# A change to a kernel

A Trainium2 kernel in raw Bass. Each change is traced through the code before it is run; then its result is given, and at the end why.

## The inputs

From the reference program:

~~~python
D_MODEL = 1024
BATCH = 1
SEQ = 512
DEPTH = 1
DEC_BATCH = 8
DEC_SEQ = 4
PAST_LEN = 4096
PAGE_SIZE = 128
SC_DIM = D_MODEL
SC_CONV_W = 3
SSD_EXPAND = 2
SSD_INNER = SSD_EXPAND * D_MODEL
SSD_HEADDIM = 64
SSD_HEADS = SSD_INNER // SSD_HEADDIM
SSD_GROUPS = 4
SSD_STATE = 128
SSD_CONV_W = 4
SSD_CONV_DIM = SSD_INNER + 2 * SSD_GROUPS * SSD_STATE
SSD_CHUNK = 128
MEM_LEN = 256
MEM_HEADS = 4
MEM_HEAD_DIM = D_MODEL // MEM_HEADS
MEM_DIM = MEM_HEADS * MEM_HEAD_DIM
N_BRANCHES = 3
IN_SIZES = (SC_DIM, SC_DIM, SC_DIM, SSD_INNER, SSD_CONV_DIM, SSD_HEADS, MEM_DIM, N_BRANCHES * D_MODEL)
IN_PROJ_DIM = 3 * SC_DIM + SSD_INNER + SSD_CONV_DIM + SSD_HEADS + MEM_DIM + N_BRANCHES * D_MODEL
N_EXP_GROUPS = 4
EXP_PER_GROUP = 8
N_EXPERTS = N_EXP_GROUPS * EXP_PER_GROUP
EXP_TOPK = 2
EXP_FF = 512
MOE_BLOCK = 128
ALPHA = (2 * DEPTH) ** 0.25
BETA = (8 * DEPTH) ** -0.25
LN_EPS = 1e-5
RMS_EPS = 1e-6
kernel_name = "hybrid_sconv_ssd_memxattn_hiermoe_deepnorm_step"
~~~

## The kernel

This version passes the check below. Parts that the changes do not touch are left out, as marked.

~~~python
from contextlib import ExitStack, contextmanager
import concourse.bass as bass
from concourse import mybir
F32 = mybir.dt.float32
F32R = mybir.dt.float32r
I32 = mybir.dt.int32
U32 = mybir.dt.uint32
ALU = mybir.AluOpType
ACT = mybir.ActivationFunctionType
AX = mybir.AxisListType
ds = bass.ds
P = 128
D = 1024
KT = D // P
SEQ, NSEQ, LS = 512, 8, 4
SAMP = NSEQ * LS
T = SEQ + SAMP
HT = T // 2
TT = -(-T // P)
TPAD = TT * P
INNER, HEADS, HD, GROUPS, NS = 2048, 32, 64, 4, 128
HG = HEADS // GROUPS
GT = HG * HD // P
# ... lines 24 to 27 left out
NG, EPG, NE, FF = 4, 8, 32, 512
# ... lines 29 to 32 left out
TMP = 576
# ... lines 34 to 39 left out
QS = 32
NQ = P // QS
QD = D // NQ
FQ = FF // NQ
FIXED, FCAP = 3, 2
CAPS = (6,) + (4,) + (3,) * 6 + (2,) * 9 + (1,) * 12
ORDER = tuple(int(c) for c in "21312312141231216121321321321")
assert sorted(ORDER) == sorted(CAPS) and FIXED + len(CAPS) == NE
# ... lines 48 to 53 stand in the diff
SKIP = 2048
C_ID, C_TRI, C_STRI, C_SUF, C_ONE = 0, 128, 256, 384, 512
C_STRIS, C_SUFS, C_BM, C_IOTA, C_PRE, C_TOK, C_G = 640, 672, 704, 712, 744, 776, 786
C_QUAD, C_SKIP, C_PART, C_KEYC, C_CAP, C_START, C_VAL, C_MEAN = 790, 791, 792, 793, 794, 795, 798, 800
CW = 928
class Count:
    def __init__(self, eng, sem):
        self.eng, self.sem, self.n, self.shift = eng, sem, 0, 0
    def done(self, ins):
        ins.then_inc(self.sem, 1)
        self.n += 1
        return ins
    def sync(self):
        self.eng.wait_ge(self.sem, self.n + self.shift)
# ... lines 68 to 75 left out
def build(nc, A):
    with ExitStack() as ctx:
        at = [nc.sbuf_base + 31 & ~31]
        def place(name, shape, dt=F32, base=None):
            size = 4
            for s in shape[1:]:
                size *= s
            size = size + 31 & ~31
            where = at[0] if base is None else base
            if base is None:
                at[0] += size
            assert where + size <= nc.sbuf_usable_end, (name, where + size - nc.sbuf_usable_end)
            return nc.alloc_sbuf_tensor_at(name, shape, dt, offset=where)
        def region(nbytes):
            where = at[0]
            at[0] += nbytes
# ... lines 92 to 94 left out
        ps = ctx.enter_context(nc.psum_tensor("ps", [P, 8, 512], F32))
        cst = place("cst", [P, CW])
        st_at = at[0]
# ... lines 98 to 110 left out
        moe_base = at[0]
        r_x = region(2 * KT * T * 4)
        xh = place("xh", [P, KT, T], F32R, r_x)
        xl = place("xl", [P, KT, T], F32R, r_x + KT * T * 4)
        tmp_at = at[0]
# ... lines 116 to 123 left out
        r_v = at[0]
        at[0] += KT * T * 4
# ... lines 126 to 164 left out
        at[0] = s0 + 20480
# ... lines 166 to 168 left out
        cv = place("cv", [P, 2, TMP], F32, r_v + 3072)
        rst = place("rst", [P, GROUPS, T], F32, tmp_at)
# ... lines 171 to 179 left out
        kvx = place("kvx", [P, 4, 2 * D], F32, r_x)
        PTs = place("PTs", [P, 2, MH, SAMP], F32, r_t + 36864)
        q = place("q", [P, KT, T], F32, r_v)
        PT = [place("PT0", [P, 2, SEQ], F32, r_t + 32768), place("PT1", [P, 2, SEQ], F32, tmp_at)]
        prob = place("prob", [P, 2, MEM], F32, tmp_at + 4096)
        Pm = place("Pm", [P, 2, 2, MH, SAMP], F32, tmp_at + 6144)
        otok = place("otok", [P, MHD], F32, tmp_at + 8192)
        Qm = place("Qm", [P, 2, KT, SAMP], F32, st_at + 1024)
        stat = place("stat", [P, 4, CHUNKS * MH + 1], F32, st_at)
        oh = place("oh", [P, KT, T], F32R, r_v)
# ... lines 190 to 193 left out
        x1 = place("x1", [P, TT, D], F32, r_x)
        lnw = place("lnw", [P, 2, D], F32, r_v)
        lnw2 = place("lnw2", [P, 2, D], F32, r_t + 8192)
        lstat = place("lstat", [P, TT, 2, 6], F32, r_x + 20480)
        lmv = place("lmv", [P, TT, 2], F32, r_x + 20736)
        lsd = place("lsd", [P, TT], F32, r_x + 20800)
        lrs = place("lrs", [P, TT], F32, r_x + 20832)
        wr = place("wr", [P, KT, NG + NE], F32, r_x + 20864)
        br = place("br", [P, NG + NE], F32, r_x + 22016)
        x1T = place("x1T", [P, 2, KT, P], F32, tmp_at)
        ra = r_x + 22176
        def small_tile(name, shape, dt=F32):
            nonlocal ra
            size = 4
            for d_ in shape[1:]:
                size *= d_
            ra += (size + 31) & ~31
            return place(name, shape, dt, ra - ((size + 31) & ~31))
        lg = small_tile("lg", [P, TT, NG + NE])
        gm, gs, gkm, m1, m2, km = (small_tile(n_, [P, TT]) for n_ in ("gm", "gs", "gkm", "m1", "m2", "km"))
        gkey, og, gex = (small_tile(n_, [P, TT, NG]) for n_ in ("gkey", "og", "gex"))
        mle, key, Msel = (small_tile(n_, [P, TT, NE]) for n_ in ("mle", "key", "Msel"))
        o12, key2 = small_tile("o12", [P, 2, TT, NE]), small_tile("key2", [P, 2, TT, NE])
        o1, o2 = o12[:, 0], o12[:, 1]
        before = small_tile("before", [P, TT + 1, NE])
        run = [small_tile(f"run{i}", [P, NE // 2 + NE]) for i in range(2)]
# ... lines 220 to 225 stand in the diff
        slotf, blkf, rowf = (small_tile(n_, [P, 2, TT]) for n_ in ("slotf", "blkf", "rowf"))
        sloti, blki = (small_tile(n_, [P, 2, TT], I32) for n_ in ("sloti", "blki"))
        obm, obe = place("obm", [P, NOV, NE], F32, tmp_at + 5632), small_tile("obe", [P, NOV])
        eidm, eidf = small_tile("eidm", [P, NE]), small_tile("eidf", [P, 1])
        ovt, eidt = small_tile("ovt", [P, NOV + 1], I32), small_tile("eidt", [P, 1], I32)
        vidx, gidx, pairi = (small_tile(n_, [P, NBLK], I32) for n_ in ("vidx", "gidx", "pairi"))
        curg, curs = small_tile("curg", [P, 4], I32), small_tile("curs", [P, 2], I32)
        assert ra <= r_x + 2 * 4 * KT * T, ra - r_x
        ar0 = tmp_at + 4 * RING * TMP
        w_at = ([r_hi, ar0 + 4 * RING * SLAB, r_t], [ar0, r_m, r_v])
# ... lines 236 to 241 stand in the diff
        sg = place("sg", [P, FQ], F32, e0 + 6144)
        hbuf = place("hbuf", [P, FQ], F32, e0 + 6656)
# ... lines 244 to 250 stand in the diff
        x_in = [sem(f"x_in{i}") for i in range(4)]
        raw_in = [sem(f"raw_in{i}") for i in range(RING)]
        w_hi = sem("w_hi")
        w_lo = sem("w_lo")
        w_free = sem("w_free")
        evac = sem("evac")
        tmp_free = sem("tmp_free")
        dve_c, pool_c = sem("dve_c"), sem("pool_c")
# ... lines 259 to 271 left out
        names = ("z_prod sq_done ss_done rms_mm rst yn_ready yh_done yl_done prod ah_done al_done spill a_vc_in mem_vc_in mem_hi mem_lo kv_a mkT_mm mkT_v "
                 "kv_st kvb_in0 kvb_in1 kvb_in2 sc_mm sm_neg sm_exp sm_p pt_mm pt_a o_mm o_hi o_lo s_own g_done kvb_used "
                 "mg_t mg_a mg_v xt_in ln_in o_bank o_tile xpre ln_sd ln_add x1_st tr_mm tr_a lg_mm r1_v r1_a r2_v rank_mm in_v "
                 "tab_mm slot_v gi_v xT_mm xT_v gu_mm sil h_v hT_mm hT_v dn_mm y_v srt_v srt_mm "
                 "g_in0 g_in1 g_in2 g_in3 sc_out0 sc_out1 cur cur_ov fin_in0 fin_in1 fin_in2 fin_in3 gate_v gd_a f_mm f_v f_a f_sd f_p f_st ov_p on").split()
        Z = {n_: sem("z_" + n_) for n_ in names}
# ... lines 278 to 280 left out
        for name, slabs, units in (("X", N_X, 24), ("S", N_S, 32), ("Z", N_Z, 16), ("B", N_B, 16), ("A", N_A, 16),
# ... lines 282 to 284 left out
        ident = cst[:, C_ID:C_ID + P]
        tri = cst[:, C_TRI:C_TRI + P]
        ones = cst[:, C_ONE:C_ONE + P]
        mean = cst[:, C_MEAN:C_MEAN + P]
        def ix(b, i=None, k=0):
            return b if i is None else i * k + b
        def fills(b, i=None, k=0):
            return 16 * (b // RING + 1) if i is None else i * (16 * k // RING) + 16 * (b // RING + 1)
# ... lines 293 to 299 left out
        def _(sp_):
            def load(b, i=None, k=0):
                sp_.wait_ge(w_lo, ix(b + 1, i, k))
                src = A["slabs"][b] if i is None else A["slabs"][ds(ix(b, i, k), 1)].rearrange("o p n -> p (o n)")
                sp_.dma_start(raw[:, b % RING], src).then_inc(raw_in[b % RING], 16)
            def load_x(c):
                sp_.dma_start(xraw[:, 2 * c:2 * c + 2], A["xT"][:, 2 * c:2 * c + 2]).then_inc(x_in[c], 16)
# ... lines 307 to 319 left out
            sp_.dma_start(cst[:], A["cst"]).then_inc(in_sem["cst"], 16)
# ... lines 321 to 449 left out
            sp_.dma_start(riota[:].rearrange("p a b -> p (a b)"), A["riota"].partition_broadcast(P)).then_inc(Z["ln_in"], 16)
            def fetch1(n_, e=None):
                if n_ >= 3:
                    sp_.wait_ge(Z["gu_mm"], sum(b_ <= n_ - 3 for b_ in BLOCKS))
                for half in range(2):
                    at_, col = w1_at[n_ % 3] + half * (W1S // 2), slice(half * (W1S // 2), (half + 1) * (W1S // 2))
                    src = A["w1"][n_][:, col] if e is None else A["w1"][ds(e, 1), :, col].rearrange("o p n -> p (o n)")
                    sp_.dma_start(arena[:, at_:at_ + W1S // 2], src).then_inc(w1_in[n_ % 3][half], 16)
            def fetch2(n_, e=None):
                if n_ >= 3:
                    sp_.wait_ge(Z["dn_mm"], sum(b_ <= n_ - 3 for b_ in BLOCKS))
                src = A["w2"][n_] if e is None else A["w2"][ds(e, 1)].rearrange("o p n -> p (o n)")
# ... lines 462 to 466 left out
            def store_x1(t):
                sp_.wait_ge(Z["ln_add"], t + 1)
                n_ = min(T, t * P + P) - t * P
                sp_.dma_start(A["x1d"].rearrange("(t c) d -> t (c d)", c=NQ)[t * P:t * P + n_], x1[0:n_, t]).then_inc(Z["x1_st"], 16)
# ... lines 471 to 478 left out
            sp_.wait_ge(Z["slot_v"], 1)
            for n_ in range(FIXED, NE):
                pos = PLACE[n_ - FIXED]
                e = sp_.value_load(eidt[pos:pos + 1, 0:1], min_val=0, max_val=NE - 1)
                fetch1(n_, e)
                fetch2(n_, e)
# ... lines 485 to 490 stand in the diff
                    e = sp_.value_load(ovt[0:1, ds(ob + 1, 1)], min_val=0, max_val=NE - 1)
                    sp_.wait_ge(Z["gu_mm"], ix(NB0, ob, 1))
                    for half in range(2):
                        at_, col = w1_at[0] + half * (W1S // 2), slice(half * (W1S // 2), (half + 1) * (W1S // 2))
                        sp_.dma_start(arena[:, at_:at_ + W1S // 2], A["w1"][ds(e, 1), :, col].rearrange("o p n -> p (o n)")
                                      ).then_inc(w1_in[0][half], 16)
                    sp_.wait_ge(Z["dn_mm"], ix(NB0, ob, 1))
# ... lines 498 to 501 left out
            for t in range(TT):
# ... lines 503 to 505 left out
                sp_.dma_start(yld[0:n_, t], rows(A["ybuf"].rearrange("(t k) d -> t (k d)", k=2 * NQ), t)
# ... lines 507 to 515 left out
        def _(pe):
            pe.sem_inc(w_free, RING)
            def slab_unit(b, ub, sh, sl, i=None, k=0, ku=0, first=True, last=True, koff=0):
                pe.wait_ge(w_lo, ix(b + RING + 1, i, k))
                if first:
                    pe.wait_ge(evac, ix(ub + 1, i, ku))
                s = b % RING
                for kk in range(KT):
                    col = slice(kk * P, kk * P + P)
                    for m, (w, x) in enumerate(((wh, sh), (wh, sl), (wl, sh))):
                        for half in range(2):
                            r = nc.tensor.matmul(ps[:, 2 * (ub % 2) + half, 0:HT], w[:, s, col],
                                                 x[:, koff + kk, half * HT:half * HT + HT],
                                                 start=first and kk == 0 and m == 0,
# ... lines 530 to 562 left out
            pe.wait_ge(in_sem["cst"], 16)
# ... lines 564 to 831 left out
            for d in range(2):
                r = nc.tensor.transpose(ps[:, 5, d * P:d * P + P], otok[:, d * P:d * P + P], ident)
# ... lines 834 to 863 left out
            def turn_tile(t):
# ... lines 865 to 867 left out
                for k in range(KT):
                    r = nc.tensor.transpose(ps[:, 2 + 2 * (t % 2) + k // 4, (k % 4) * P:(k % 4) * P + P], x1[:, t, k * P:k * P + P],
                                            ident)
# ... lines 871 to 894 left out
            pe.wait_ge(Z["r2_v"], 1)
            stri = cst[:, C_STRI:C_STRI + P]
            flat = lambda ap: ap.rearrange("p t e -> p (t e)")
            nc.tensor.matmul(ps[:, 0, 0:TT * NE], stri, flat(Msel[:]), start=True, stop=False)
            pe.wait_ge(Z["r2_v"], 2)
# ... lines 900 to 922 stand in the diff
                k = 1 if ob is not None else 0
                b_ = 0 if ob is not None else BLOCKS[n_]
                pe.wait_ge(Z["xT_v"], ix(n_ + 2, ob, k))
                pe.wait_ge(Z["h_v"], ix(n_ + 1, ob, k))
                for kk in range(KT):
                    if kk % (KT // 2) == 0:
                        pe.wait_ge(w1_in[b_ % 3][kk // (KT // 2)], 16 * (b_ // 3 + 1) if ob is None else ix(16 * (W1_USES + 1), ob, 16))
                    for c in range(NQ):
                        at_ = w1_at[b_ % 3] + kk * D + c * 2 * FQ
                        r = nc.tensor.matmul(ps[QS * c:QS * c + QS, 2, 0:2 * FQ], xT[:, s, kk % 2, kk // 2 * QS:kk // 2 * QS + QS],
                                             arena[:, at_:at_ + 2 * FQ], start=kk == 0, stop=kk == KT - 1)
                r.then_inc(Z["gu_mm"], 1)
            def turn_h(n_, i=None, k=0):
                pe.wait_ge(Z["h_v"], ix(n_ + 2, i, k))
                pe.wait_ge(Z["hT_v"], ix(n_ + 1, i, k))
                nc.tensor.transpose(ps[:, 4, 0:P], hbuf[:], ident).then_inc(Z["hT_mm"], 1)
            def down(n_, ob=None):
                k = 1 if ob is not None else 0
                b_ = 0 if ob is not None else BLOCKS[n_]
                pe.wait_ge(Z["hT_v"], ix(n_ + 2, ob, k))
                pe.wait_ge(Z["y_v"], ix(n_ + 1, ob, k))
                pe.wait_ge(w2_in[b_ % 3], 16 * (b_ // 3 + 1) if ob is None else ix(16 * (W2_USES + 1), ob, 16))
                for c in range(NQ):
                    for q_ in range(NQ):
                        at_ = w2_at[b_ % 3] + c * D + q_ * QD
                        r = nc.tensor.matmul(ps[QS * q_:QS * q_ + QS, 5, 0:QD], hTb[:, QS * c:QS * c + QS],
                                             arena[:, at_:at_ + QD], start=c == 0, stop=c == NQ - 1)
                r.then_inc(Z["dn_mm"], 1)
# ... lines 951 to 956 stand in the diff
                if n_ + 1 < NB0:
                    turn_x(n_ + 1, (n_ + 1) % 4)
# ... lines 959 to 965 stand in the diff
                    turn_x(NB0, 1, ob, 1, ix(16 * (NB0 // 4 + 1), ob, 16))
                    gate_up(NB0, 1, ob)
                    turn_h(NB0, ob, 1)
                    down(NB0, ob)
            def own_part(t):
# ... lines 971 to 992 left out
        def _(act):
            act.sem_inc(evac, 2)
            def split(b, i=None, k=0):
                act.wait_ge(raw_in[b % RING], fills(b, i, k))
                act.wait_ge(w_free, ix(b + 1, i, k))
                nc.scalar.activation(wh[:, b % RING], raw[:, b % RING], ACT.Copy).then_inc(w_hi, 1)
# ... lines 999 to 1006 left out
            def high_x(c):
                act.wait_ge(x_in[c], 16)
                nc.scalar.activation(xh[:, 2 * c:2 * c + 2], xraw[:, 2 * c:2 * c + 2, 0:T], ACT.Copy).then_inc(x_hi, 1)
# ... lines 1010 to 1014 left out
            def conv_in(m, dst, first, i=None):
                u = first + m
                take(u, u, i, 4, 4)
                slot, pr = tmp[:, m % RING], pair(m)
                nc.scalar.activation(slot[:, 3:3 + HT], pr[:, 0], ACT.Copy)
                nc.scalar.activation(slot[:, 3 + HT:3 + SEQ], pr[:, 1, 0:SEQ - HT], ACT.Copy)
                nc.scalar.activation(prompt_sample(slot, 3)[1][:, :, :], by_seq(pr[:, 1, SEQ - HT:HT]), ACT.Copy).then_inc(evac, 1)
                split(u + 2, i, 4)
                act.wait_ge(tmp_free, ix(u + 5, i, 4))
                row = cv[:, m % 2]
                out = dst[:, m] if i is None else dst[:, ds(ix(m, i, 4), 1)].rearrange("p o t -> p (o t)")
                nc.scalar.activation(out[:, 0:SEQ], row[:, 0:SEQ], ACT.Silu)
                nc.scalar.activation(by_seq(out[:, SEQ:T]),
                                     row[:, SEQ + 3:SEQ + 3 + NSEQ * 7].rearrange("p (b l) -> p b l", l=7)[:, :, 0:LS],
# ... lines 1029 to 1032 left out
            nc.scalar.activation(dpart[:].rearrange("p (h t) -> p h t", h=2), ps[:, 4:6, 0:HT], ACT.Copy).then_inc(dt_a, 1)
# ... lines 1034 to 1069 left out
            def evacuate_s(r, k):
# ... lines 1071 to 1077 left out
                else:
                    act.wait_ge(w_free, b + RING + 1)
                    nc.scalar.activation(q[:, 2 * k + r - 6].rearrange("p (h t) -> p h t", h=2), pair(u), ACT.Copy).then_inc(evac, 1)
# ... lines 1081 to 1090 left out
            for it in range(STEPS):
                b, k, r = S0["S"] + 2 * it, it // 4, 2 * (it % 4)
                act.wait_ge(pe_a, it + 1)
                nc.scalar.activation(btok[:], ps[:, 6, 0:P], ACT.Copy).then_inc(btok_ready, 1)
# ... lines 1095 to 1124 left out
            def high_y(j):
                act.wait_ge(Z["yn_ready"], j + 1)
                nc.scalar.activation(yh[:, j], xs[:, j], ACT.Copy).then_inc(Z["yh_done"], 1)
# ... lines 1128 to 1156 left out
            for m in range(N_A):
# ... lines 1158 to 1160 left out
                if m == 7:
                    act.wait_ge(Z["mem_vc_in"], 16)
                    nc.scalar.activation(mmh[:], memraw[:], ACT.Copy).then_inc(Z["mem_hi"], 1)
# ... lines 1164 to 1184 left out
            def turned(it, out):
                act.wait_ge(Z["pt_mm"], it + 1)
                nc.scalar.activation(out, ps[:, 6, 0:2 * P].rearrange("p (m t) -> p m t", m=2), ACT.Copy).then_inc(Z["pt_a"], 1)
            def high_o(n_):
                act.wait_ge(Z["o_mm"], n_ + 1)
                nc.scalar.activation(oh[:, n_, 0:SEQ], ps[:, 7, :], ACT.Copy).then_inc(Z["o_hi"], 1)
            softmax(0, ps[:, 4, 0:MEM])
            softmax(1, ps[:, 5, 0:MEM])
            for k in range(KT):
# ... lines 1194 to 1196 left out
                nc.scalar.activation(gM[:, k].rearrange("p (h t) -> p h t", h=2), pair(u), ACT.Copy).then_inc(evac, 1)
# ... lines 1198 to 1215 left out
            nc.scalar.activation(oh[:].rearrange("p (h d) t -> p d h t", d=2)[:, :, :, SEQ:T],
                                 ps[:, 5, 0:MEM].rearrange("p (d h t) -> p d h t", d=2, h=MH), ACT.Copy).then_inc(Z["o_hi"], 1)
            def high_merged(k):
                act.wait_ge(Z["mg_t"], k + 1)
                nc.scalar.activation(mgh[:, k, 0:T], merged[:, k], ACT.Copy).then_inc(Z["mg_a"], 1)
            for m in range(KT):
# ... lines 1222 to 1224 left out
                evacuate(b, u, ACT.Copy)
# ... lines 1226 to 1234 left out
            def turned_tile(t):
                act.wait_ge(Z["tr_mm"], t + 1)
                nc.scalar.activation(x1T[:, t % 2].rearrange("p (h k) q -> p h (k q)", h=2),
                                     ps[:, 2 + 2 * (t % 2):4 + 2 * (t % 2), :], ACT.Copy).then_inc(Z["tr_a"], 1)
# ... lines 1239 to 1245 left out
            act.wait_ge(Z["r1_v"], 1)
            nc.scalar.activation(gex[:], gex[:], ACT.Exp).then_inc(Z["r1_a"], 1)
            act.wait_ge(Z["r1_v"], 2)
            nc.scalar.activation(m2[:], m2[:], ACT.Exp).then_inc(Z["r1_a"], 1)
            act.sem_inc(Z["xT_v"], 1)
            def x_copy(n_, s, i=None, k=0):
# ... lines 1252 to 1258 stand in the diff
                nc.scalar.activation(sg[:], ps[:, 2, 0:FQ], ACT.Silu).then_inc(Z["sil"], 1)
            x_copy(0, 0)
            silu(0)
            x_copy(1, 1)
            silu(1)
            x_copy(2, 0)
            act.wait_ge(Z["gate_v"], 1)
            for t in range(TT):
                for k in range(2):
                    nc.scalar.activation(gd[:, 2 * t + k], ident, ACT.Copy, scale=gate[:, t, k:k + 1])
            nc.scalar.activation(gd[:, 2 * TT], ident, ACT.Copy, scale=ALPHA).then_inc(Z["gd_a"], 1)
            with act.Fori(0, (NB0 - 4) // 2) as i:
                for par in range(2):
                    silu(2 + par, i, 2)
                    x_copy(3 + par, 1 - par, i, 2)
# ... lines 1274 to 1280 stand in the diff
                    x_copy(NB0, 1, ob, 1)
                    silu(NB0, ob, 1)
            for t in range(TT):
                n = min(T, t * P + P) - t * P
                act.wait_ge(Z["f_a"], t + 1)
                nc.scalar.activation(lsd[0:n, t:t + 1], lmv[0:n, t, 1:2], ACT.Sqrt, bias=small[0:n, 41:42]).then_inc(Z["f_sd"], 1)
        @block.gpsimd
        def _(pool):
# ... lines 1289 to 1304 left out
            for x_ in xg:
# ... lines 1306 to 1308 left out
            pool.wait_ge(Z["gi_v"], 1)
            def gather(n_, s, i=None, k=0, wait=True):
                if wait:
                    pool.wait_ge(Z["xT_mm"], ix(n_ - 3, i, k))
                col = slice(n_, n_ + 1) if i is None else ds(ix(n_, i, k), 1)
                nc.gpsimd.tensor_copy(curg[:, s:s + 1], gidx[:, col]).then_inc(Z["cur"], 1)
            def gather_go(s, cnt):
                if cnt is not None:
                    pool.wait_ge(Z["cur"], cnt)
                    pool.sem_inc(Z["on"], 1)
                nc.gpsimd.indirect_dma_start(out=xg[s][:], out_offset=None, in_=A["x1d"],
                                             in_offset=bass.IndirectOffsetOnAxis(ap=gidx[:, s:s + 1] if cnt is None else curg[:, s:s + 1],
                                                                                 axis=0),
                                             bounds_check=NQ * T - 1, oob_is_err=False).then_inc(Z[f"g_in{s}"], 16)
            def scatter(n_, s, cnt, i=None, k=0):
                pool.wait_ge(Z["y_v"], ix(n_ + 2, i, k))
                col = slice(n_, n_ + 1) if i is None else ds(ix(n_, i, k), 1)
                nc.gpsimd.tensor_copy(curs[:, s:s + 1], vidx[:, col]).then_inc(Z["cur"], 1)
                pool.wait_ge(Z["cur"], cnt)
                pool.sem_inc(Z["on"], 1)
                nc.gpsimd.indirect_dma_start(out=A["ybuf"], out_offset=bass.IndirectOffsetOnAxis(ap=curs[:, s:s + 1], axis=0),
                                             in_=yb[:, s], in_offset=None, bounds_check=2 * NQ * T - 1, oob_is_err=False
# ... lines 1331 to 1336 stand in the diff
                    gather_go(par, ix(1 + 2 * par, i, 8))
# ... lines 1338 to 1344 stand in the diff
                    pool.wait_ge(Z["sc_out1"], ix(16 * (NB0 // 2), ob, 16))
                    pool.wait_ge(Z["xT_mm"], ix(NB0, ob, 1))
                    nc.gpsimd.tensor_copy(curg[:, 1:2], gidx[:, ds(ob + NB0, 1)]).then_inc(Z["cur_ov"], 1)
                    pool.wait_ge(Z["cur_ov"], ix(1, ob, 2))
                    pool.sem_inc(Z["on"], 1)
                    nc.gpsimd.indirect_dma_start(out=xg[1][:], out_offset=None, in_=A["x1d"],
                                                 in_offset=bass.IndirectOffsetOnAxis(ap=curg[:, 1:2], axis=0),
                                                 bounds_check=NQ * T - 1, oob_is_err=False).then_inc(Z["g_in1"], 16)
                    pool.wait_ge(Z["y_v"], ix(NB0 + 2, ob, 1))
                    nc.gpsimd.tensor_copy(curs[:, 1:2], vidx[:, ds(ob + NB0, 1)]).then_inc(Z["cur_ov"], 1)
                    pool.wait_ge(Z["cur_ov"], ix(2, ob, 2))
                    pool.sem_inc(Z["on"], 1)
                    nc.gpsimd.indirect_dma_start(out=A["ybuf"], out_offset=bass.IndirectOffsetOnAxis(ap=curs[:, 1:2], axis=0),
                                                 in_=yb[:, 1], in_offset=None, bounds_check=2 * NQ * T - 1, oob_is_err=False
# ... lines 1359 to 1362 left out
            pool.sem_inc(Z["ov_p"], 1)
        @block.vector
        def _(dve):
            c_ = Count(dve, dve_c)
            v = nc.vector
            dve.sem_inc(w_lo, RING)
            dve.sem_inc(tmp_free, RING)
            dve.sem_inc(silu_done, 2)
# ... lines 1371 to 1384 left out
            def steps():
                dve.wait_ge(dt_mm, 2)
                dve.wait_ge(in_sem["dt"], 48)
                dve.wait_ge(in_sem["cst"], 16)
                bias = dtb[:, 0].unsqueeze(1).to_broadcast([P, TT, HEADS])
# ... lines 1390 to 1407 left out
                v.scalar_tensor_tensor(da_tok[:], dt_tok[:], -1.0, small[:, 0:HEADS].unsqueeze(1).to_broadcast([P, TT, HEADS]),
                                       ALU.mult, ALU.mult).then_inc(dt_v, 1)
                dve.wait_ge(dt_v, 1)
                v.tensor_tensor(da_seq[0:SAMP], da_tok[0:SAMP, CHUNKS].unsqueeze(1).to_broadcast([SAMP, NSEQ, HEADS]),
                                cst[0:SAMP, C_BM:C_BM + NSEQ].unsqueeze(2).to_broadcast([SAMP, NSEQ, HEADS]), ALU.mult).then_inc(dt_v, 1)
# ... lines 1413 to 1418 left out
            def conv(m, i=None):
# ... lines 1420 to 1422 left out
                dve.wait_ge(pads, 2 * m + 2 if i is None else i * 8 + 2 * m + 2)
# ... lines 1424 to 1452 left out
            def conv_a(j):
# ... lines 1454 to 1459 left out
                row, w_ = vrow[:, 0:n_], lambda k: wsc[:, j, k:k + 1]
# ... lines 1461 to 1464 left out
                dve.sem_inc(tmp_free, 1)
# ... lines 1466 to 1481 left out
            def low_a(j):
# ... lines 1483 to 1486 left out
                dve.sem_inc(tmp_free, 2)
            for it in range(STEPS):
# ... lines 1489 to 1496 left out
                v.tensor_tensor(Mt[:, s], Mt[:, s], cbm[:].unsqueeze(1).to_broadcast([P, HG, P]), ALU.mult).then_inc(mready, 1)
# ... lines 1498 to 1531 left out
                if it % 4 == 3:
                    low_a(2 * k + 1)
                    dve.sem_inc(tmp_free, 2)
# ... lines 1535 to 1545 left out
            def z_sum(z):
# ... lines 1547 to 1549 left out
                if z % GT:
                    row = ssum[:, z // GT, 0:SEQ]
                    v.tensor_tensor(row, row, tmp[:, z % RING, 0:SEQ], ALU.add).then_inc(tmp_free, 1)
                else:
                    dve.sem_inc(tmp_free, 1)
# ... lines 1555 to 1558 left out
            def sample(g):
# ... lines 1560 to 1573 left out
                dve.sem_inc(s_free, 1)
                dve.wait_ge(mexp, STEPS + 1)
                rows = M_s[:, g * HG:g * HG + HG]
                v.tensor_tensor(rows, rows, cbm_s[:].unsqueeze(1).to_broadcast([SAMP, HG, SAMP]), ALU.mult).then_inc(mready, 1)
# ... lines 1578 to 1656 left out
            v.tensor_reduce(ssum[:, :, SEQ:T], scr[:].rearrange("p (g j) t -> p g t j", g=GROUPS), AX.X, ALU.add).then_inc(Z["ss_done"], 1)
# ... lines 1658 to 1674 left out
            dve.sem_inc(tmp_free, KT)
# ... lines 1676 to 1681 left out
            for m in range(N_A):
# ... lines 1683 to 1691 left out
                if m % 4 == 3:
                    c_.sync()
                    dve.sem_inc(tmp_free, 4)
# ... lines 1695 to 1771 left out
            dve.sem_inc(tmp_free, KT)
# ... lines 1773 to 1776 left out
            for m in range(KT):
# ... lines 1778 to 1786 left out
                dve.sem_inc(tmp_free, 1)
# ... lines 1788 to 1794 left out
            for t in range(TT):
                n = min(P, T - t * P)
                row = x1[0:n, t, 0:512]
                v.scalar_tensor_tensor(row, row, ALPHA, ps[0:n, t, :], ALU.mult, ALU.add).then_inc(Z["o_bank"], 1)
# ... lines 1799 to 1802 left out
            def norm_tile(t):
# ... lines 1804 to 1808 left out
                row = x1[0:n, t, 512:1024]
                v.scalar_tensor_tensor(row, row, ALPHA, ps[0:n, (TT + t) % 8, :], ALU.mult, ALU.add).then_inc(Z["o_bank"], 1)
                dve.wait_ge(Z["o_bank"], TT + t + 1)
                c_.done(v.bn_stats(lstat[0:n, t, 1], row))
# ... lines 1813 to 1838 left out
            def do(ins_):
                c_.done(ins_)
                c_.sync()
            def bc3(ap, n_):
                return ap.unsqueeze(2).to_broadcast([P, TT, n_])
            def first_max(vals, n_, iota, mx, kx, key_, onehot):
                do(v.tensor_reduce(mx[:], vals, AX.X, ALU.max))
                do(v.tensor_tensor(key_[:], vals, bc3(mx[:], n_), ALU.is_equal))
                do(v.tensor_tensor(key_[:], key_[:], iota.unsqueeze(1).to_broadcast([P, TT, n_]), ALU.mult))
                do(v.tensor_reduce(kx[:], key_[:], AX.X, ALU.max))
                do(v.tensor_tensor(onehot, key_[:], bc3(kx[:], n_), ALU.is_equal))
# ... lines 1850 to 1853 left out
            c_.done(v.tensor_tensor(fixed0[:], cst[:, C_PRE:C_PRE + NE], riota[:, 0, 0:NE], ALU.mult))
            dve.wait_ge(Z["lg_mm"], 1)
            do(v.tensor_tensor(lg[:], ps[:, 6, 0:TT * (NG + NE)].rearrange("p (t e) -> p t e", t=TT),
                               br[:].unsqueeze(1).to_broadcast([P, TT, NG + NE]), ALU.add))
            first_max(lg[:, :, 0:NG], NG, cst[:, C_G:C_G + NG], gm, gkm, gkey, og[:])
            v.tensor_tensor(gex[:], lg[:, :, 0:NG], bc3(gm[:], NG), ALU.subtract).then_inc(Z["r1_v"], 1)
            do(v.tensor_scalar(gkey[:], og[:], 1.0, 3e38, ALU.subtract, ALU.mult))
            do(v.tensor_tensor(mle[:].rearrange("p t (g e) -> p t g e", g=NG), lg[:, :, NG:].rearrange("p t (g e) -> p t g e", g=NG),
                               gkey[:].unsqueeze(3).to_broadcast([P, TT, NG, EPG]), ALU.add))
            iota = cst[:, C_IOTA:C_IOTA + NE]
            first_max(mle[:], NE, iota, m1, km, key, o1)
            do(v.scalar_tensor_tensor(mle[:], o1, -3e38, mle[:], ALU.mult, ALU.add))
            first_max(mle[:], NE, iota, m2, km, key, o2)
            do(v.tensor_tensor(Msel[:], o1, o2, ALU.add))
            v.tensor_scalar(Msel[:, TT - 1], Msel[:, TT - 1], cst[:, C_VAL:C_VAL + 1], None, ALU.mult).then_inc(Z["r2_v"], 1)
            dve.wait_ge(Z["r2_v"], 1)
            do(v.tensor_copy(before[:, 1], Msel[:, 0]))
            for t in range(1, TT):
                r = v.tensor_tensor(before[:, t + 1], before[:, t], Msel[:, t], ALU.add)
                if t < TT - 1:
# ... lines 1874 to 1888 stand in the diff
            place_ = ps[0:NE, 3, 0:NE]
            c_.done(v.tensor_scalar(onehot[0:NE, 0], place_, part, cst[0:NE, C_CAP:C_CAP + 1], ALU.is_equal, ALU.mult))
            do(v.tensor_scalar(onehot[0:NE, 1], place_, part, cst[0:NE, C_START:C_START + 1], ALU.is_equal, ALU.mult))
# ... lines 1892 to 1898 stand in the diff
            do(v.tensor_copy(row(run[0], 0), cnti[:]))
            c_.done(v.tensor_tensor(d1[:], startr, pre, ALU.subtract))
            c_.done(v.tensor_tensor(thr[:], capr, pre, ALU.add))
            c_.done(v.scalar_tensor_tensor(ovf[:], row(run[0], 0), -float(QS), capr, ALU.mult, ALU.subtract))
            for n_ in range(5):
                a, b = run[n_ % 2], run[1 - n_ % 2]
                do(v.tensor_tensor(row(b, 0), row(a, 0), row(a, 1 << n_), ALU.add))
            total = row(run[1], 0)
            c_.done(v.tensor_tensor(ovf[:], ovf[:], startr, ALU.subtract))
            do(v.tensor_scalar(d2[:], total, float(QS), float(QS * NB0), ALU.mult, ALU.add))
            c_.done(v.tensor_tensor(d2[:], d2[:], ovf[:], ALU.add))
            c_.done(v.tensor_tensor(key[:], key[:], over_t(d1[:]), ALU.mult))
            do(v.tensor_tensor(Msel[:], rank, over_t(thr[:]), ALU.is_ge))
            c_.done(v.tensor_tensor(mle[:], mle[:], key[:], ALU.add))
            do(v.tensor_tensor(Msel[:], Msel[:], over_t(d2[:]), ALU.mult))
            do(v.tensor_tensor(mle[:], mle[:], Msel[:], ALU.add))
            do(v.tensor_tensor(key2[:], mle[:].unsqueeze(1).to_broadcast([P, 2, TT, NE]), o12[:], ALU.mult))
            do(v.tensor_reduce(slotf[:], key2[:], AX.X, ALU.add))
            do(v.tensor_copy(sloti[:], slotf[:]))
            do(v.tensor_scalar(blki[:], sloti[:], 5, None, ALU.logical_shift_right))
            do(v.tensor_copy(blkf[:], blki[:]))
            c_.done(v.scalar_tensor_tensor(rowf[:], blkf[:], -float(QS), slotf[:], ALU.mult, ALU.add))
            wide = lambda ap: ap.unsqueeze(2).to_broadcast([P, 2 * TT, NBLK])
            blocks = inblk[:].rearrange("p k t b -> p (k t) b")
            do(v.tensor_tensor(blkeq[:], wide(blkf[:].rearrange("p k t -> p (k t)")),
                               riota[:, 0, 0:NBLK].unsqueeze(1).to_broadcast([P, 2 * TT, NBLK]), ALU.is_equal))
            c_.done(v.tensor_tensor(blocks, wide(cst[:, C_TOK:C_TOK + 2 * TT]), blkeq[:], ALU.mult))
            for k in range(2):
                c_.sync()
                v.tensor_tensor(inrow[:, k], rowf[:, k].unsqueeze(2).to_broadcast([P, TT, P]),
                                riota[:, 1].unsqueeze(1).to_broadcast([P, TT, P]), ALU.is_equal).then_inc(Z["in_v"], 1)
            dve.wait_ge(Z["r1_a"], 2)
            do(v.tensor_reduce(gs[:], gex[:], AX.X, ALU.add))
# ... lines 1932 to 1979 stand in the diff
                    hidden(NB0, ob, 1)
                    h_copy(NB0, ob, 1)
                    y_copy(NB0, 1, ob, 1, ix(16 * (NB0 // 2), ob, 16))
            for t in range(TT):
                n = min(T, t * P + P) - t * P
                pair_ = ps[0:n, 2 * (t % 4):2 * (t % 4) + 2, :]
# ... lines 1986 to 2004 left out
def kernel(**inputs):
# ... lines 2006 to 2008 left out
    I = {k: np.asarray(v)[0] if np.asarray(v).ndim and k not in ("x_prompt", "x_sample", "mem_prompt") else np.asarray(v)
         for k, v in inputs.items()}
# ... lines 2011 to 2040 left out
    tri = np.triu(np.ones((P, P), np.float32))
    same = np.kron(np.eye(NSEQ, dtype=np.float32), np.ones((LS, LS), np.float32))
    cst = np.zeros((P, CW), np.float32)
    cst[:, C_ID:C_ID + P] = np.eye(P)
    cst[:, C_TRI:C_TRI + P] = tri
    cst[:, C_STRI:C_STRI + P] = np.triu(np.ones((P, P)), 1)
    cst[:, C_SUF:C_SUF + P] = np.tril(np.ones((P, P)), -1)
# ... lines 2048 to 2050 left out
    cst[:SAMP, C_SUFS:C_SUFS + SAMP] = np.tril(np.ones((SAMP, SAMP)), -1) * same
    cst[:S3, C_BM:C_BM + NSEQ] = np.tile(np.kron(np.eye(NSEQ), np.ones((LS, 1))), (3, 1))
    cst[:, C_IOTA:C_IOTA + NE] = NE - np.arange(NE)
    pre = QS * FCAP * (np.arange(NE) < FIXED)
# ... lines 2055 to 2063 left out
    cst[PLACE, C_START] = QS * (FIXED * FCAP + np.cumsum((0,) + ORDER[:-1]))
    cst[:T - (TT - 1) * P, C_VAL] = 1
    ins = {
        "xT": cols(x.T), "cst": cst, "slabs": np.stack(stream), "wdt": np.concatenate([cols(w[:, o_dt:o_dt + HEADS]), np.tile(np.eye(HEADS, dtype=np.float32), (P // HEADS, 1))[:, None]], 1),
# ... lines 2068 to 2109 left out
~~~

## The check

Each version is built for the chip and then run in the instruction-level simulator with its race detector on. The run must end, and the outputs must be finite and agree with the reference within bounds. A version can fail by a data race, a semaphore race, a deadlock, NaN or inf, wrong values, a read of memory that it has not written, or a refusal by the build. The simulator fills memory that was never written with NaN and refuses most reads of bytes that still belong to an earlier tile. The race detector takes semaphore waits and drains, with what follows from them, as order. Queue order serves between TensorE's matmuls and transposes, except in the row-tile case below; on another engine it does not order a compute instruction's write after an earlier compute instruction's read, whatever the distance. It also counts as data races, when nothing orders them, two engines on one PSUM bank and 32-partition quadrant, reads included; two matmuls from different row tiles of one tiling mode into one bank and quadrant; and two Pool instructions in which different Q7 cores both read or both write the same 16 partitions, the cores being counted from each operand's start partition. A wait on an engine's compute instruction covers its earlier compute instructions. Most reads of SBUF or PSUM bytes last written under another tensor's name are refused, padding included.

## Change 1, to the kernel above

~~~diff
--- before.py
+++ after.py
@@ -48,6 +48,7 @@
 PLACE = [[p for p, c in enumerate(CAPS) if c == cap][ORDER[:n].count(cap)] for n, cap in enumerate(ORDER)]
 BLOCKS = [n for n, cap in enumerate((FCAP,) * FIXED + ORDER) for _ in range(cap)]
 NB0 = len(BLOCKS)
+NF = FIXED * FCAP
 NOV = 28
 NBLK = NB0 + NOV
 W1S, W2S = KT * D, FF // P * D
@@ -220,6 +221,7 @@
         cnti = small_tile("cnti", [P, NE], I32)
         ovf, thr, d1, d2, keyr, c31, iprev, fixed0 = (small_tile(n_, [P, NE]) for n_ in (
             "ovf", "thr", "d1", "d2", "keyr", "c31", "iprev", "fixed0"))
+        fok, fslot, fkey = small_tile("fok", [P, TT, FIXED]), small_tile("fslot", [P, TT, FIXED]), small_tile("fkey", [P, 2, TT, FIXED])
         keyc, cmpT, onehot = small_tile("keyc", [P, 1]), small_tile("cmpT", [P, NE]), small_tile("onehot", [P, 2, NE])
         riota = small_tile("riota", [P, 2, P])
         gate = small_tile("gate", [P, TT, 2])
@@ -236,6 +238,7 @@
         w1_at, w2_at = ([(a_ - ar0) // 4 for a_ in at_] for at_ in w_at)
         arena = place("arena", [P, (r_t - ar0) // 4 + W1S], F32, ar0)
         e0 = r_t + 4 * W1S
+        print("SZ", moe_base-st_at, tmp_at-moe_base, r_x+2*4*KT*T-ra, nc.sbuf_usable_end-e0-7168, ar0-tmp_at, nc.sbuf_usable_end, r_v, at[0])
         xg = [place(f"xg{i}", [P, QD], F32, at_) for i, at_ in enumerate((e0, e0 + 1024, r_hi + 4 * W1S, r_hi + 4 * W1S + 1024))]
         yb = place("yb", [P, 2, QD], F32, e0 + 2048)
         xT = place("xT", [P, 2, 2, P], F32, e0 + 4096)
@@ -244,7 +247,10 @@
         hTb = place("hTb", [P, P], F32, r_m + 4 * W2S)
         inrow = place("inrow", [P, 2, TT, P], F32R, tmp_at)
         inblk = place("inblk", [P, 2, TT, NBLK], F32R, tmp_at + 8 * TT * P)
-        blkeq = place("blkeq", [P, 2 * TT, NBLK], F32, e0 + 2048)
+        blkeq = place("blkeq", [P, 2 * TT, NBLK], F32, tmp_at + 8 * TT * (P + NBLK))
+        finrow = place("finrow", [P, 2, TT, P], F32R, e0 + 2048)
+        finblk = place("finblk", [P, 2, TT, NF], F32R, e0 + 2048 + 8 * TT * P)
+        fblkeq = place("fblkeq", [P, 2 * TT, NF], F32, tmp_at + 8 * TT * (P + NBLK))
         yld = place("yld", [P, TT, 2 * D], F32, r_hi)
         gd = place("gd", [P, 2 * TT + 1, P], F32, tmp_at)
         in_sem = {k: sem("in_" + k) for k in ("cst", "dt", "conv", "norm")}
@@ -485,6 +491,7 @@
             sp_.wait_ge(Z["gu_mm"], sum(b_ <= NE - 3 for b_ in BLOCKS))
             for n_, name in enumerate(("ln2_g", "ln2_b")):
                 sp_.dma_start(lnw2[:, n_], A[name].partition_broadcast(P)).then_inc(Z["ln_in"], 16)
+            sp_.wait_ge(Z["slot_v"], 2)
             first_over = sp_.value_load(ovt[0:1, 0:1], min_val=0, max_val=NE)
             with sp_.If(first_over < NE):
                 with sp_.Fori(0, NBLK - NB0) as ob:
@@ -900,23 +907,25 @@
             nc.tensor.matmul(ps[:, 0, 0:TT * NE], ones, flat(before[:, 0:TT]), start=False, stop=True)
             nc.tensor.matmul(ps[:, 1, 0:NE], ones, before[:, TT], start=True, stop=True)
             nc.tensor.matmul(ps[0:NE, 1, 2 * NE:2 * NE + 1], before[:, TT], ones[:, 0:1], start=True, stop=True).then_inc(Z["rank_mm"], 1)
+            def table(row, blk, out, first):
+                for k in range(2):
+                    pe.wait_ge(Z["in_v"], first + k + 1)
+                    for t in range(TT):
+                        n = min(P, T - t * P)
+                        r = nc.tensor.matmul(out, row[0:n, k, t], blk[0:n, k, t],
+                                             start=k == 0 and t == 0, stop=k == 1 and t == TT - 1)
+                r.then_inc(Z["tab_mm"], 1)
+            table(finrow, finblk, ps[:, 2, 0:NF], 0)
             pe.wait_ge(Z["srt_v"], 1)
             nc.tensor.matmul(ps[:, 3, 0:NE], ones[0:NE], cmpT[0:NE], start=True, stop=True).then_inc(Z["srt_mm"], 1)
             pe.wait_ge(Z["srt_v"], 2)
-            nc.tensor.matmul(ps[:, 4, 0:2 * NE], ones[0:NE], onehot[0:NE].rearrange("p a e -> p (a e)"), start=True, stop=True
+            nc.tensor.matmul(ps[:, 6, 0:2 * NE], ones[0:NE], onehot[0:NE].rearrange("p a e -> p (a e)"), start=True, stop=True
                              ).then_inc(Z["srt_mm"], 1)
-            for k in range(2):
-                pe.wait_ge(Z["in_v"], k + 1)
-                for t in range(TT):
-                    n = min(P, T - t * P)
-                    r = nc.tensor.matmul(ps[:, 2, 0:NBLK], inrow[0:n, k, t], inblk[0:n, k, t],
-                                         start=k == 0 and t == 0, stop=k == 1 and t == TT - 1)
-            r.then_inc(Z["tab_mm"], 1)
             def turn_x(n_, s, i=None, k=0, fill=None):
                 pe.wait_ge(Z[f"g_in{s}"], fill if fill is not None else 16 * (n_ // 4 + 1))
                 pe.wait_ge(Z["xT_v"], ix(n_ + 1, i, k))
                 for half in range(2):
-                    r = nc.tensor.transpose(ps[:, 0, half * P:half * P + P], xg[s][:, half * P:half * P + P], ident)
+                    r = nc.tensor.transpose(ps[:, 7, half * P:half * P + P], xg[s][:, half * P:half * P + P], ident)
                 r.then_inc(Z["xT_mm"], 1)
             W1_USES = W2_USES = -(-NE // 3)
             def gate_up(n_, s, ob=None):
@@ -951,6 +960,7 @@
             turn_x(0, 0)
             gate_up(0, 0)
             turn_x(1, 1)
+            table(inrow, inblk, ps[:, 3, P:P + NBLK], 2)
             turn_h(0)
             for n_ in range(1, NB0):
                 gate_up(n_, n_ % 2)
@@ -959,7 +969,7 @@
                 down(n_ - 1)
                 turn_h(n_)
             down(NB0 - 1)
-            pe.wait_ge(Z["slot_v"], 1)
+            pe.wait_ge(Z["slot_v"], 2)
             first_over = pe.value_load(ovt[0:1, 0:1], min_val=0, max_val=NE)
             with pe.If(first_over < NE):
                 with pe.Fori(0, NBLK - NB0) as ob:
@@ -1252,7 +1262,7 @@
                 act.wait_ge(Z["xT_mm"], ix(n_ + 1, i, k))
                 if n_ >= 2:
                     act.wait_ge(Z["gu_mm"], ix(n_ - 1, i, k))
-                nc.scalar.activation(xT[:, s].rearrange("p h q -> p (h q)"), ps[:, 0, 0:2 * P], ACT.Copy).then_inc(Z["xT_v"], 1)
+                nc.scalar.activation(xT[:, s].rearrange("p h q -> p (h q)"), ps[:, 7, 0:2 * P], ACT.Copy).then_inc(Z["xT_v"], 1)
             def silu(n_, i=None, k=0):
                 act.wait_ge(Z["gu_mm"], ix(n_ + 1, i, k))
                 act.wait_ge(Z["h_v"], ix(n_ + 1, i, k))
@@ -1274,7 +1284,7 @@
             silu(NB0 - 2)
             x_copy(NB0 - 1, 1)
             silu(NB0 - 1)
-            act.wait_ge(Z["slot_v"], 1)
+            act.wait_ge(Z["slot_v"], 2)
             first_over = act.value_load(ovt[0:1, 0:1], min_val=0, max_val=NE)
             with act.If(first_over < NE):
                 with act.Fori(0, NBLK - NB0) as ob:
@@ -1331,6 +1341,7 @@
                                              ).then_inc(Z[f"sc_out{s}"], 16)
             for n_ in range(4):
                 gather_go(n_, None)
+            pool.wait_ge(Z["gi_v"], 2)
             with pool.Fori(0, NB0 // 4 - 1) as i:
                 for par in range(4):
                     gather(4 + par, par, i, 4)
@@ -1338,7 +1349,7 @@
                     scatter(par, par % 2, ix(2 + 2 * par, i, 8), i, 4)
             for n_ in range(NB0 - 4, NB0):
                 scatter(n_, n_ % 2, 2 * (NB0 - 4) + 1 + n_ - (NB0 - 4))
-            pool.wait_ge(Z["slot_v"], 1)
+            pool.wait_ge(Z["slot_v"], 2)
             first_over = pool.value_load(ovt[0:1, 0:1], min_val=0, max_val=NE)
             with pool.If(first_over < NE):
                 with pool.Fori(0, NBLK - NB0) as ob:
@@ -1874,15 +1885,50 @@
                     do(r)
             r.then_inc(Z["r2_v"], 1)
             v.tensor_tensor(m2[:], m2[:], m1[:], ALU.subtract).then_inc(Z["r1_v"], 1)
+            for n_ in ("h_v", "hT_v", "y_v"):
+                dve.sem_inc(Z[n_], 1)
+            def hidden(n_, i=None, k=0):
+                dve.wait_ge(Z["sil"], ix(n_ + 1, i, k))
+                v.tensor_tensor(hbuf[:], sg[:], ps[:, 2, FQ:2 * FQ], ALU.mult).then_inc(Z["h_v"], 1)
+            def h_copy(n_, i=None, k=0):
+                dve.wait_ge(Z["hT_mm"], ix(n_ + 1, i, k))
+                v.tensor_copy(hTb[:], ps[:, 4, 0:P]).then_inc(Z["hT_v"], 1)
+            def y_copy(n_, s, i=None, k=0, fill=None):
+                dve.wait_ge(Z["dn_mm"], ix(n_ + 1, i, k))
+                if fill is not None or n_ >= 2:
+                    dve.wait_ge(Z[f"sc_out{s}"], fill if fill is not None else ix(16 * (n_ // 2), i, 16))
+                v.tensor_copy(yb[:, s], ps[:, 5, 0:QD]).then_inc(Z["y_v"], 1)
             dve.wait_ge(Z["rank_mm"], 1)
             row = lambda ap, d_: ap[:, NE // 2 - d_:NE // 2 + NE - d_]
             cnt, pre = ps[:, 1, 0:NE], cst[:, C_PRE:C_PRE + NE]
             rank = ps[:, 0, 0:TT * NE].rearrange("p (t e) -> p t e", t=TT)
             over_t = lambda ap: ap.unsqueeze(1).to_broadcast([P, TT, NE])
             part = cst[0:NE, C_PART:C_PART + 1]
+            over_f = lambda ap: ap[:, 0:FIXED].unsqueeze(1).to_broadcast([P, TT, FIXED])
+            c_.done(v.tensor_tensor(fok[:], rank[:, :, 0:FIXED], over_f(pre), ALU.is_lt))
+            do(v.scalar_tensor_tensor(fslot[:], rank[:, :, 0:FIXED], 1.0, over_f(fixed0), ALU.add, ALU.add))
+            do(v.tensor_tensor(fslot[:], fslot[:], fok[:], ALU.mult))
+            do(v.tensor_tensor(fkey[:], fslot[:].unsqueeze(1).to_broadcast([P, 2, TT, FIXED]), o12[:, :, :, 0:FIXED], ALU.mult))
+            do(v.tensor_reduce(slotf[:], fkey[:], AX.X, ALU.add))
+            do(v.tensor_scalar(sloti[:], slotf[:], float(QS - 1), None, ALU.add))
+            do(v.tensor_scalar(blki[:], sloti[:], 5, None, ALU.logical_shift_right))
+            do(v.tensor_copy(blkf[:], blki[:]))
+            c_.done(v.scalar_tensor_tensor(rowf[:], blkf[:], -float(QS), slotf[:], ALU.mult, ALU.add))
+            do(v.tensor_tensor(fblkeq[:], blkf[:].rearrange("p k t -> p (k t)").unsqueeze(2).to_broadcast([P, 2 * TT, NF]),
+                               riota[:, 0, 1:NF + 1].unsqueeze(1).to_broadcast([P, 2 * TT, NF]), ALU.is_equal))
+            c_.done(v.tensor_tensor(finblk[:].rearrange("p k t b -> p (k t) b"), cst[:, C_TOK:C_TOK + 2 * TT].unsqueeze(2).to_broadcast(
+                [P, 2 * TT, NF]), fblkeq[:], ALU.mult))
+            for k in range(2):
+                c_.sync()
+                v.scalar_tensor_tensor(finrow[:, k], rowf[:, k].unsqueeze(2).to_broadcast([P, TT, P]), float(QS - 1),
+                                       riota[:, 1].unsqueeze(1).to_broadcast([P, TT, P]), ALU.add, ALU.is_equal).then_inc(Z["in_v"], 1)
             c_.done(v.scalar_tensor_tensor(keyr[0:NE], ps[0:NE, 1, 0:NE], 64.0, iprev[0:NE], ALU.mult, ALU.add))
             do(v.scalar_tensor_tensor(keyc[0:NE], ps[0:NE, 1, 2 * NE:2 * NE + 1], 64.0, cst[0:NE, C_KEYC:C_KEYC + 1], ALU.mult, ALU.add))
             v.tensor_scalar(cmpT[0:NE], keyr[0:NE], keyc[0:NE, 0:1], None, ALU.is_lt).then_inc(Z["srt_v"], 1)
+            dve.wait_ge(Z["tab_mm"], 1)
+            do(v.tensor_scalar(pairi[:, 0:NF], ps[:, 2, 0:NF], float(SKIP), None, ALU.add))
+            do(v.tensor_scalar(pairi[:, 0:NF], pairi[:, 0:NF], 1, None, ALU.logical_shift_right))
+            v.tensor_scalar(gidx[:, 0:NF], pairi[:, 0:NF], float(NQ), cst[:, C_QUAD:C_QUAD + 1], ALU.mult, ALU.add).then_inc(Z["gi_v"], 1)
             c_.done(v.tensor_tensor(mle[:], rank, over_t(fixed0[:]), ALU.add))
             c_.done(v.tensor_tensor(key[:], rank, over_t(pre), ALU.is_ge))
             dve.wait_ge(Z["srt_mm"], 1)
@@ -1892,7 +1938,7 @@
             dve.sem_inc(Z["srt_v"], 1)
             do(v.scalar_tensor_tensor(c31[:], cnt, float(QS - 1), pre, ALU.add, ALU.subtract))
             dve.wait_ge(Z["srt_mm"], 2)
-            capr, startr = ps[:, 4, 0:NE], ps[:, 4, NE:2 * NE]
+            capr, startr = ps[:, 6, 0:NE], ps[:, 6, NE:2 * NE]
             do(v.tensor_tensor(ovf[:], c31[:], capr, ALU.subtract))
             do(v.tensor_scalar(cnti[:], ovf[:], 0.0, None, ALU.max))
             do(v.tensor_scalar(cnti[:], cnti[:], 5, None, ALU.logical_shift_right))
@@ -1932,48 +1978,38 @@
             do(v.scalar_tensor_tensor(gs[:], m2[:], 1.0, gs[:], ALU.add, ALU.mult))
             do(v.reciprocal(gate[:, :, 0], gs[:]))
             c_.done(v.tensor_tensor(gate[:, :, 1], gate[:, :, 0], m2[:], ALU.mult))
-            dve.wait_ge(Z["tab_mm"], 1)
-            do(v.tensor_scalar(pairi[:], ps[:, 2, 0:NBLK], float(SKIP), None, ALU.add))
-            do(v.tensor_scalar(pairi[:], pairi[:], 1, None, ALU.logical_shift_right))
-            v.tensor_scalar(gidx[:], pairi[:], float(NQ), cst[:, C_QUAD:C_QUAD + 1], ALU.mult, ALU.add).then_inc(Z["gi_v"], 1)
-            c_.done(v.tensor_scalar(vidx[:], ps[:, 2, 0:NBLK], float(NQ), cst[:, C_SKIP:C_SKIP + 1], ALU.mult, ALU.add))
-            c_.done(v.tensor_tensor(obm[:], total.unsqueeze(1).to_broadcast([P, NOV, NE]),
-                                    riota[:, 0, 0:NOV].unsqueeze(2).to_broadcast([P, NOV, NE]), ALU.is_le))
+            hidden(0)
+            dve.wait_ge(Z["tab_mm"], 2)
+            pairs = ps[:, 3, P:P + NBLK]
+            c_.done(v.tensor_scalar(vidx[:], pairs, float(NQ), cst[:, C_SKIP:C_SKIP + 1], ALU.mult, ALU.add))
+            do(v.tensor_scalar(pairi[:, NF:], pairs[:, NF:], float(SKIP), None, ALU.add))
+            do(v.tensor_scalar(pairi[:, NF:], pairi[:, NF:], 1, None, ALU.logical_shift_right))
+            do(v.tensor_scalar(gidx[:, NF:], pairi[:, NF:], float(NQ), cst[:, C_QUAD:C_QUAD + 1], ALU.mult, ALU.add))
+            dve.sem_inc(Z["gi_v"], 1)
+            dve.sem_inc(Z["gate_v"], 1)
+            h_copy(0)
             do(v.tensor_scalar(eidm[0:NE], place_, part, None, ALU.is_equal))
             do(v.tensor_tensor(eidm[0:NE], eidm[0:NE], riota[0:NE, 0, 0:NE], ALU.mult))
-            c_.done(v.tensor_reduce(obe[:], obm[:], AX.X, ALU.add))
             do(v.tensor_reduce(eidf[0:NE], eidm[0:NE], AX.X, ALU.add))
-            c_.done(v.tensor_copy(ovt[:, 0:1], obe[:, 0:1]))
-            c_.done(v.tensor_scalar(ovt[:, 1:NOV + 1], obe[:], float(NE - 1), None, ALU.min))
             do(v.tensor_copy(eidt[0:NE], eidf[0:NE]))
             dve.sem_inc(Z["slot_v"], 1)
-            dve.sem_inc(Z["gate_v"], 1)
-            for n_ in ("h_v", "hT_v", "y_v"):
-                dve.sem_inc(Z[n_], 1)
-            def hidden(n_, i=None, k=0):
-                dve.wait_ge(Z["sil"], ix(n_ + 1, i, k))
-                v.tensor_tensor(hbuf[:], sg[:], ps[:, 2, FQ:2 * FQ], ALU.mult).then_inc(Z["h_v"], 1)
-            def h_copy(n_, i=None, k=0):
-                dve.wait_ge(Z["hT_mm"], ix(n_ + 1, i, k))
-                v.tensor_copy(hTb[:], ps[:, 4, 0:P]).then_inc(Z["hT_v"], 1)
-            def y_copy(n_, s, i=None, k=0, fill=None):
-                dve.wait_ge(Z["dn_mm"], ix(n_ + 1, i, k))
-                if fill is not None or n_ >= 2:
-                    dve.wait_ge(Z[f"sc_out{s}"], fill if fill is not None else ix(16 * (n_ // 2), i, 16))
-                v.tensor_copy(yb[:, s], ps[:, 5, 0:QD]).then_inc(Z["y_v"], 1)
-            hidden(0)
-            h_copy(0)
             for n_ in range(1, 4):
                 hidden(n_)
                 y_copy(n_ - 1, (n_ - 1) % 2)
                 h_copy(n_)
+            do(v.tensor_tensor(obm[:], total.unsqueeze(1).to_broadcast([P, NOV, NE]),
+                               riota[:, 0, 0:NOV].unsqueeze(2).to_broadcast([P, NOV, NE]), ALU.is_le))
+            do(v.tensor_reduce(obe[:], obm[:], AX.X, ALU.add))
+            c_.done(v.tensor_copy(ovt[:, 0:1], obe[:, 0:1]))
+            do(v.tensor_scalar(ovt[:, 1:NOV + 1], obe[:], float(NE - 1), None, ALU.min))
+            dve.sem_inc(Z["slot_v"], 1)
             with dve.Fori(0, (NB0 - 4) // 2) as i:
                 for par in range(2):
                     hidden(4 + par, i, 2)
                     y_copy(3 + par, 1 - par, i, 2)
                     h_copy(4 + par, i, 2)
             y_copy(NB0 - 1, 1)
-            dve.wait_ge(Z["slot_v"], 1)
+            dve.wait_ge(Z["slot_v"], 2)
             first_over = dve.value_load(ovt[0:1, 0:1], min_val=0, max_val=NE)
             with dve.If(first_over < NE):
                 with dve.Fori(0, NBLK - NB0) as ob:
~~~

### Trace

1. Hunks, in the diff's order.
   - `NF = FIXED * FCAP` = 6.
   - Small tiles `fok`, `fslot`, `fkey`; a build-time `print`.
   - `blkeq` moves from `e0 + 2048` to `tmp_at + 8 * TT * (P + NBLK)`. `finrow`, `finblk` are at `e0 + 2048` onward, `fblkeq` is at the new `blkeq` address.
   - SP waits `slot_v` 2 before `ovt`.
   - PE: `table()` runs twice, into bank 2 (columns 0:6) and bank 3 (from column 128). The capacity row moves from bank 4 to 6, and `turn_x` from bank 0 to 7.
   - PE, ACT, Pool and DVE overflow waits become `slot_v` 2. ACT `x_copy` reads bank 7. Pool waits `gi_v` 2 before its loop.
   - DVE: helpers and initial increments move up, a fixed-expert table pass is added, `hidden(0)` comes before the full table, and `obm`/`ovt` come after three blocks.

2. Constants. T = 544 and TT = 5. `CAPS` sums to 6+4+18+18+12 = 58, so NB0 = 6+58 = 64 and NBLK = 92. In w2, W2S = 4*1024 words = 16384 bytes.

3. Small-tile space. From 22176, the printed tiles bring `ra` to r_x+33664 without the new ones. These add 64+64+128 = 256, giving 33920. The assert limit is 2*4*8*544 = 34816, so the assert holds.

4. Do `in_v` counts match? The fixed pass gives 1 and 2, and `table(finrow, ..., 0)` waits 1 and 2. The full pass gives 3 and 4, and `table(inrow, ..., 2)` waits 3 and 4. `c_.sync()` precedes each `finrow` write, so `finblk` and `rowf` have landed. `tab_mm` becomes 1, then 2, matching both DVE waits.

5. Bank 2: can `gate_up(0)` overwrite the fixed table while DVE reads it? The read `pairi[:, 0:NF]` precedes `gi_v` 1. Pool gathers after `gi_v` 1, `turn_x(0,0)` waits `g_in0`, and ACT's copy raises `xT_v`, on which `gate_up(0)` waits. This chain orders it.

6. Bank 3: place matmul at 0:32, full table at 128:220. DVE reads `place_` for `onehot` before `in_v` 3. It reads it again for `eidm` only after `tab_mm` 2. The second table's `start=True` clears bits and not data, as the Trainium skill's PSUM page states, so the place values survive. No concurrent access.

7. Banks 6 and 7. DVE's read of the `lg` logits from bank 6 precedes `r2_v` 1, which PE has waited on before the capacity matmul. Bank 7's last norm read on DVE also precedes `r2_v`. ACT's reads of bank 7 are followed by `xT_v`, which each later `turn_x` and `gate_up` awaits, so PE's final use of the pair 6,7 also comes after them.

8. Does `hidden(0)` before `tab_mm` 2 lock up? PE runs `turn_x(0)`, `gate_up(0)`, `turn_x(1)`, then the second table. `h_v` 1 was given early, `in_v` 4 is raised before `hidden(0)`, and `silu(0)` needs only `gu_mm` 1 and `h_v` 1. No cycle. `turn_h(0)` waits `h_v` 2, from `hidden(0)`.

9. `finrow` occupies e0+2048 to e0+7168 (2*5*128*4 = 5120) and `finblk` the next 240 bytes. They overlap `yb`, `xT`, `sg`, `hbuf`. The first writer among these is `x_copy(0)`, downstream of `gi_v` 1, hence of `tab_mm` 1, when the PE reads are complete. Closed. The usable end is not printed; r_t+40176 is only a little beyond `PTs` (ending at r_t+37888), so nothing printed shows a refusal.

10. Same-engine write after read on DVE: `rowf` is read by `finrow[:, 1]`, then rewritten in the full pass. The `do(...)` for `keyc` synchronises on a later DVE instruction, which covers the earlier read. `pairi` columns 0:6 and 6: are disjoint.

11. Where does the moved `blkeq` lie? Its offset is 8*5*(128+92) = 8800 from `tmp_at`. Its size is 10*92*4 = 3680, so it covers tmp_at+8800 to tmp_at+12480. `fblkeq` needs only 240 bytes, ending at 9040.

12. Where does the scratch end? `ar0 = tmp_at + 4 * RING * TMP` and TMP = 576. RING's definition is left out, but looped code bounds it. `conv_in` advances four slabs per trip, `split(u + 2, i, 4)`, while the slot is the fixed `b % RING`, and `fills` adds `16 * k // RING`. This is consistent only if RING divides 4. The largest choice gives 9216 bytes, which is also where `otok` (8192+1024) and the old `obm` (5632+3584) end. So `ar0` is at most tmp_at+9216, and `blkeq` passes it by at least 3264 bytes.

13. What lives at `ar0`? `w_at` gives W2 slot 0 as `ar0`. `fetch2(0)` loads expert 0's w2 into `arena` there, over 16384 bytes per partition. The overlap is tmp_at+9216 to tmp_at+12480.

14. Is `fetch2(0)` ordered against the DVE accesses to `blkeq`? SP's printed loop after `slot_v` 1 starts at `FIXED` = 3, so experts 0 to 2 are fetched earlier, in lines left out. For n_ < 3 the helper has no `dn_mm` wait. DVE's first `slot_v` increment comes after `blkeq` is written and read. DVE has no printed wait on `w2_in` before `do(v.tensor_tensor(blkeq[:], ...))`. `do` waits only on `dve_c`. A DMA write and the DVE write thus touch the same bytes with no order. The old address, in `yb`'s area, was outside the weight slots.

15. Could some later event protect it? `down(0)` waits `w2_in[0]`, but on PE and long after `blkeq`. If the DMA landed first, DVE would overwrite w2 rows, and `down(0)` would read bytes written under another name. If DVE went first, the DMA could spoil `blkeq` before `inblk` is formed. The unordered pair is met at the earlier of these points.

16. Other moved pieces: `obm` (5632 to 9216) is written after `tab_mm` 2, so `inblk` is free. `gd` ends at 5632, and `gate_v` follows `tab_mm` 2 with the gate synchronised. `ovt` is read by all engines after `slot_v` 2, and `eidt` by SP after `slot_v` 1. All close.

17. Weighing: the only fault found is `blkeq` running into W2 slot 0 beside `fetch2(0)`, independent of routing data. The stale-name read and wrong values would follow only later. The forecast is a data race.

Verdict before the run: it fails with a data race (chance of passing: 6 in 100).

### Result

The version failed with a data race.

~~~text
RaceCondition: Single-core race (core 0)
WRITE(blkeq_215) without proper synchronization with prior op WRITE(arena_203) that updates w2_in0 to 16, but this WRITE only waited on w2_in0 >= 0. The prior op is SDMA packets on HWDGE queue of SP (qSPDynamicHW) engines 0,1,2,3,4,5,6,7,8,9,10,11,12,13,14,15 (#292 on engine 0).
Prior Instruction I-746 :  SP DMACopy wait:S[w_lo]>=156 out=[dt.float32@arena_203_set:[[37888, 128], [1, 4096]]] in=[dt.float32@in_w2_set:[[4096, 128], [1, 4096]]] queue=qSPDynamicHW mode=Copy oob_is_err=True cce_op=AluOpType.bypass single_packet=False ant_dge_precooked=True  update:S[w2_in0]+=16
Current Instruction I-16435 : DVE TensorTensor out=[dt.float32@blkeq_215_set:[[920, 128], [1, 920]]] in=[dt.float32@blkf_188_set:[[10, 128], [1, 10], [0, 92]], dt.float32@riota_185_set:[[256, 128], [0, 10], [1, 92]]] op=AluOpType.is_equal  update:S[dve_c]++1
~~~

## Trying a fix

Steps 11 to 14 found this fault. The write of `blkeq_215` by I-16435 meets I-746, the [1, 4096] load into `arena_203` that raises `w2_in0`, on which DVE waited only for 0. A repair needs 3680 bytes outside the weight slots; the destination `inblk` has exactly that size and is free, so the comparison can be formed there.

~~~diff
--- before.py
+++ after.py
@@ -248,5 +248,4 @@
         inrow = place("inrow", [P, 2, TT, P], F32R, tmp_at)
         inblk = place("inblk", [P, 2, TT, NBLK], F32R, tmp_at + 8 * TT * P)
-        blkeq = place("blkeq", [P, 2 * TT, NBLK], F32, tmp_at + 8 * TT * (P + NBLK))
         finrow = place("finrow", [P, 2, TT, P], F32R, e0 + 2048)
         finblk = place("finblk", [P, 2, TT, NF], F32R, e0 + 2048 + 8 * TT * P)
@@ -1967,7 +1966,7 @@
             wide = lambda ap: ap.unsqueeze(2).to_broadcast([P, 2 * TT, NBLK])
             blocks = inblk[:].rearrange("p k t b -> p (k t) b")
-            do(v.tensor_tensor(blkeq[:], wide(blkf[:].rearrange("p k t -> p (k t)")),
+            do(v.tensor_tensor(blocks, wide(blkf[:].rearrange("p k t -> p (k t)")),
                                riota[:, 0, 0:NBLK].unsqueeze(1).to_broadcast([P, 2 * TT, NBLK]), ALU.is_equal))
-            c_.done(v.tensor_tensor(blocks, wide(cst[:, C_TOK:C_TOK + 2 * TT]), blkeq[:], ALU.mult))
+            c_.done(v.tensor_tensor(blocks, wide(cst[:, C_TOK:C_TOK + 2 * TT]), blocks, ALU.mult))
             for k in range(2):
                 c_.sync()
~~~

`inblk` ends at tmp_at+8800, short of `ar0`, and `fblkeq` ends at tmp_at+9040, so neither touches W2 slot 0. The comparison gives only 0 and 1, exact in F32R; `do` separates it from the multiply, which reads and writes the same elements. Counts stay unchanged. The new risk is a Vector read of the F32R view. A larger one is a fault in the later reordered blocks that this race hid; the traced chains there look closed. Chance of passing: 82 in 100.

The patched version passed the check.

The passing run confirms that forming the comparison in `inblk` removes the race, and that no second fault which the check finds was hidden behind it; the patched version was not run on a chip. The patch cures the fault: no weight byte is shared, no order is added and no overlap or part of the change is given up. "short of `ar0`" rests on RING, whose definition is left out. Another place to mend is the line that places `blkeq`, at an address outside the arena.

## Why change 1 failed

The deciding rule comes from the check: a DMA's write and an engine's write to the same bytes must be ordered by semaphore waits or drains, or what follows from them, and the message shows that DVE's write was not ordered after the load.

In the older kernel `blkeq` lay at `e0 + 2048`, outside the weight slots, and `gi_v` held back the block loop that reuses those bytes.

A chip would be exposed: by the message, DVE's write had not waited for the load, so expert 0's weights or the mask could be spoiled (not run).

The trace in hindsight. The forecast was right, by the right cause. Steps 11 to 14 decided it. One slip: step 9's "They overlap `yb`, `xT`, `sg`, `hbuf`" holds for `finrow` only, since `hbuf` ends at e0+7168, where `finblk` begins. Step 12 inferred RING from loop arithmetic, and step 14 inferred the early fetch from left-out lines. The message settles the early fetch and its missing order, and shows that the build accepted the space left open in step 9. It does not print RING. The patched version passed, which bears out that this was the one fault the check finds. Step 15's later consequences were not run.

To carry over. When a scratch tile is moved, add its byte size to the new offset and compare the end with the next region. If they overlap, check whether every access to the shared bytes, a prefetch DMA's included, is ordered with the scratch tile's writes and reads.
